# A change to a kernel

A Trainium2 kernel in Tile. Each change is traced through the code before it is run; then its result is given, and at the end why.

## The inputs

From the reference program:

~~~python
D_MODEL = 2048
BATCH = 1
SEQ = 256
DEPTH = 1
DEC_BATCH = 8
DEC_SEQ = 8
PAST_LEN = 2048
PAGE_SIZE = 128
D_MIX = D_MODEL
D_A = D_MIX // 2
A_HEADS = 8
A_EXPAND = 128
A_VDIM = D_A // A_HEADS
FORGET_DIM = A_HEADS * A_EXPAND
C_CONV = D_MIX - D_A
CONV_W = 31
CHUNK = 64
D_FF = 5632
MEM_LEN = 256
XA_HEADS = 4
XA_HDIM = 128
XA_DIM = XA_HEADS * XA_HDIM
D_IN = 2 * FORGET_DIM + 2 * D_A + 2 * C_CONV
EPS = 1e-6
FFN_RES = 0.5
kernel_name = 'hymba_hgrn2_conformer_macaron_step'
_drawn_inputs = setup_inputs
def setup_inputs(seed: int = 0) -> dict:
    key = jax.random.key(seed)
    ks = iter(jax.random.split(key, 48))
    def nrm(shape, scale):
        return scale * jax.random.normal(next(ks), shape, jnp.float32)
    def gain(shape):
        return 1.0 + nrm(shape, 0.05)
    return {
        'x_prompt': nrm((BATCH, SEQ, D_MODEL), 1.0),
        'x_sample': nrm((DEC_BATCH, DEC_SEQ, D_MODEL), 1.0),
        'mem_prompt': nrm((BATCH, MEM_LEN, D_MODEL), 1.0),
        'state_hgrn': nrm((DEPTH, DEC_BATCH, A_HEADS, A_EXPAND, A_VDIM), 0.1),
        'state_conv': nrm((DEPTH, DEC_BATCH, CONV_W - 1, C_CONV), 0.5),
        'cache_mem_k': nrm((DEPTH, DEC_BATCH, MEM_LEN, XA_HEADS, XA_HDIM), 1.0),
        'cache_mem_v': nrm((DEPTH, DEC_BATCH, MEM_LEN, XA_HEADS, XA_HDIM), 1.0),
        'norm_ffn1': gain((DEPTH, D_MODEL)),
        'ffn1_w_gate': nrm((DEPTH, D_MODEL, D_FF), D_MODEL ** -0.5),
        'ffn1_w_up': nrm((DEPTH, D_MODEL, D_FF), D_MODEL ** -0.5),
        'ffn1_w_down': nrm((DEPTH, D_FF, D_MODEL), D_FF ** -0.5),
        'norm_mix': gain((DEPTH, D_MODEL)),
        'w_in': nrm((DEPTH, D_MODEL, D_IN), D_MODEL ** -0.5),
        'hgrn_lb': nrm((DEPTH + 1, FORGET_DIM), 0.5),
        'hgrn_gnorm': gain((DEPTH, A_VDIM)),
        'conv_w': nrm((DEPTH, CONV_W, C_CONV), CONV_W ** -0.5),
        'conv_b': nrm((DEPTH, C_CONV), 0.02),
        'conv_ln_g': gain((DEPTH, C_CONV)),
        'conv_ln_b': nrm((DEPTH, C_CONV), 0.02),
        'w_out': nrm((DEPTH, D_MIX, D_MODEL), D_MIX ** -0.5),
        'norm_xattn': gain((DEPTH, D_MODEL)),
        'norm_mem': gain((DEPTH, D_MODEL)),
        'xattn_wq': nrm((DEPTH, D_MODEL, XA_DIM), D_MODEL ** -0.5),
        'xattn_wk': nrm((DEPTH, D_MODEL, XA_DIM), D_MODEL ** -0.5),
        'xattn_wv': nrm((DEPTH, D_MODEL, XA_DIM), D_MODEL ** -0.5),
        'xattn_wo': nrm((DEPTH, XA_DIM, D_MODEL), XA_DIM ** -0.5),
        'norm_ffn2': gain((DEPTH, D_MODEL)),
        'ffn2_w_gate': nrm((DEPTH, D_MODEL, D_FF), D_MODEL ** -0.5),
        'ffn2_w_up': nrm((DEPTH, D_MODEL, D_FF), D_MODEL ** -0.5),
        'ffn2_w_down': nrm((DEPTH, D_FF, D_MODEL), D_FF ** -0.5),
        'norm_final': gain((D_MODEL,)),
    }
def setup_inputs(seed=0):
    import zlib
    import numpy as np
    out = dict(_drawn_inputs(seed))
    spreads = {}
    factors = {'hgrn_gnorm': 3.158,
     'conv_b': 3.677,
     'conv_ln_b': 7.799,
     'norm_xattn': 8.0,
     'norm_ffn2': 3.359}
    for name, (base, spread) in spreads.items():
        noise = np.random.default_rng([zlib.crc32(name.encode()), seed]).standard_normal(out[name].shape)
        drawn = base * np.exp(spread * noise) if base else spread * noise
        out[name] = __import__('jax').numpy.asarray(drawn.astype(out[name].dtype))
    for name, factor in factors.items():
        out[name] = (out[name] * factor).astype(out[name].dtype)
    return out
~~~

## The kernel

This version passes the check below. Parts that the changes do not touch are left out, as marked.

~~~python
import contextlib
import dataclasses
import numpy as np
import concourse.bacc as bacc
import concourse.bass as bass
import concourse.tile as tile
from concourse import bass_utils, mybir
F32 = mybir.dt.float32
F32R = mybir.dt.float32r
U8 = mybir.dt.uint8
AF = mybir.ActivationFunctionType
ALU = mybir.AluOpType
AX = mybir.AxisListType
P = 128
DM = 2048
KT = DM // P
FF = 5632
FT = FF // P
NP = 256
NS = 64
T = NP + NS
NSEQ = 8
TS = 8
NH = 8
NC = 8
TAPS = 31
PAD = TAPS - 1
USEQ = PAD + TS
UW = PAD + NP + NSEQ * USEQ
XH = 4
MEM = 256
XCUTS = ((0, 1), (1, 2), (2, 4), (4, 8), (8, 12), (12, 16))
HEAD = 2
EPS = 1e-6
PARTS = [8, 8, 8, 8, 8, 4]
LEVELS = [(0, T), (1, T), (2, T), (4, T), (8, NP), (16, NP), (32, NP)]
V_NORM = {"ffn1": 0, "mix": 16, "xattn": 32, "mem": 48, "ffn2": 64, "final": 80}
V_LB = 96
V_GN = 112
V_CB = 113
V_LG = 121
V_LBIAS = 129
V_CW = 137
V_TOT = V_CW + TAPS * NC
G_TOT = 2 * 3 * FT + 8 + 48 + 16 + 4 + 4
CRATE = 1.65
def mixer_order():
    convs = [("c", i) for i in range(NC)]
    heads = [("h", i) for i in range(NH)]
    return convs[:1] + [p for pair in zip(convs[1:], heads) for p in pair] + heads[-1:]
def restride(ap, offset, dims):
    base = ap.ap
    return dataclasses.replace(ap, offset=ap.offset + offset, ap=[list(base[0])] + [list(d) for d in dims])
def hymba(tc, A, O):
    nc = tc.nc
    count = [0]
    def tl(pool, shape, dt, tag, bufs):
        count[0] += 1
        return pool.tile(shape, dt, tag=tag, name=f"{tag}_{count[0]}", bufs=bufs)
    def after(ins, first):
        tc.add_manual_dep(
            ins.ins,
            first.ins.name,
            mybir.DependencyInfo(mybir.DependencyClass.NoSync, mybir.DependencyReason.DATA),
            reason="accumulation",
        )
    with (
        tc.tile_pool(name="const", bufs=1) as cp,
        tc.tile_pool(name="main", bufs=1) as mp,
        tc.tile_pool(name="psum", bufs=1, space=bass.MemoryType.PSUM) as pp,
    ):
        def phase(name):
            return tc.tile_pool(name=name, bufs=1, reuse_waits="tile")
        def acc():
            return tl(pp, [P, 512], F32, "acc", 4)
        def sm():
            return tl(pp, [P, 512], F32, "sm", 4)
        vec = cp.tile([P, V_TOT], F32, name="vec")
        x0 = cp.tile([P, KT + T], F32, name="x0")
        xparts = [x0[:, KT:].unsqueeze(1)]
        for k0, k1 in XCUTS[1:]:
            xparts.append(cp.tile([P, k1 - k0, T], F32, name=f"x{k0}"))
        xs = [xp[:, k - k0, :] for (k0, k1), xp in zip(XCUTS, xparts) for k in range(k0, k1)]
        ones = cp.tile([P, P], F32, name="ones")
        ident = cp.tile([P, P], F32, name="ident")
        eps = cp.tile([P, 1], F32, name="eps")
        msk = cp.tile([P, len(LEVELS), T], U8, name="msk")
        vmask = cp.tile([P, NSEQ], F32, name="vmask")
        sel = cp.tile([P, NS], F32, name="sel")
        at = [cp.tile([P, T], F32, name=f"at{i}") for i in range(2)]
        lb = cp.tile([P, NH], F32, name="lb")
        oml = cp.tile([P, NH], F32, name="oml")
        noml = cp.tile([P, NH], F32, name="noml")
        kT = cp.tile([P, XH, MEM], F32, name="kT")
        vM = cp.tile([P, 2, 512], F32, name="vM")
        rmem = cp.tile([P, MEM], F32, name="rmem")
        def norm(name, k):
            c = V_NORM[name] + k
            return vec[:, c : c + 1]
        def split(hi, lo, src):
            nc.scalar.copy(hi, src)
            nc.vector.tensor_tensor(lo, src, hi.bitcast(F32), ALU.subtract)
        def pair(tag, w=T):
            return (tl(mp, [P, w], F32R, tag + "h", 16), tl(mp, [P, w], F32R, tag + "l", 17 if tag == "h" else 16))
        fetched = [0]
        units = []
        upos = [0]
        ahead = [4]
        def load(cuts=(0, 1024)):
            raw = tl(mp, [P, 1024], F32, "raw", 3)
            hi = tl(mp, [P, 1024], F32R, "whi", 4)
            lo = tl(mp, [P, 1024], F32R, "wlo", 4)
            g, u = divmod(fetched[0], 2)
            for a, b in zip(cuts, cuts[1:]):
                nc.sync.dma_start(raw[:, a:b], A["w"][g, :, u * 1024 + a : u * 1024 + b])
            units.append((hi, lo))
            fetched[0] += 1
            return raw, hi, lo
        def fetch():
            with tc.high_priority():
                raw, hi, lo = load()
                split(hi, lo, raw)
        def unit():
            while fetched[0] < 2 * G_TOT and fetched[0] < upos[0] + ahead[0]:
                fetch()
            u = units[upos[0]]
            units[upos[0]] = None
            upos[0] += 1
            return u
        queues = []
        def pump():
            for q in queues:
                q["due"] = q.get("due", 0) + q["rate"]
                while q["due"] >= 1:
                    q["due"] -= 1
                    while q["jobs"]:
                        try:
                            next(q["jobs"][0])
                            break
                        except StopIteration:
                            q["jobs"].pop(0)
        def drain():
            while any(q["jobs"] for q in queues):
                pump()
            queues.clear()
        mms = [0]
        pace = [4]
        def tick(n):
            mms[0] += n
            if mms[0] >= pace[0]:
                mms[0] -= pace[0]
                pump()
        def mm3(out, w, kk, xh, xl, first, last):
            hi = w[0][:, kk * P : (kk + 1) * P]
            lo = w[1][:, kk * P : (kk + 1) * P]
            nc.tensor.matmul(out, hi, xh, start=first, stop=False)
            nc.tensor.matmul(out, hi, xl, start=False, stop=False)
            nc.tensor.matmul(out, lo, xh, start=False, stop=last)
            tick(1)
        def strip(xg, ps, between=None):
            for half in range(2):
                if half and between is not None:
                    between()
                w = unit()
                for kk in range(8):
                    k = half * 8 + kk
                    mm3(ps, w, kk, *xg[k], k == 0, k == KT - 1)
        def root(r, ps, n):
            v = tl(mp, [P, r.shape[-1]], F32, "sq", 2)
            a = sm()[:, : r.shape[-1]]
            nc.scalar.activation(r, ps, AF.Sqrt, bias=eps, scale=1.0 / n)
            nc.scalar.activation(v, ps, AF.Identity, bias=eps, scale=1.0 / n)
            nc.vector.reciprocal(r, r)
            nc.scalar.activation(a, r, AF.Square)
            nc.vector.scalar_tensor_tensor(a, v, -0.5, a, ALU.mult, ALU.mult)
            nc.vector.scalar_tensor_tensor(r, a, 1.5, r, ALU.add, ALU.mult)
        class Stat:
            def __init__(self, tail=False):
                self.n = 0
                self.tail = tail
            def add(self, x):
                if self.n == 0:
                    self.total = tl(mp, [P, T], F32, "ssq", 1)
                    nc.scalar.activation(self.total, x, AF.Square)
                else:
                    s = tl(mp, [P, T], F32, "sq", 2)
                    nc.scalar.activation(s, x, AF.Square)
                    if self.n < KT - 1 or not self.tail:
                        nc.gpsimd.tensor_tensor(self.total, self.total, s, ALU.add)
                    else:
                        self.last = s
                self.n += 1
            def rstd(self):
                ps = sm()
                nc.tensor.matmul(ps[:, :T], ones, self.total, start=True, stop=not self.tail)
                if self.tail:
                    nc.tensor.matmul(ps[:, :T], ones, self.last, start=False, stop=True)
                r = tl(mp, [P, T], F32, "r", 1)
                root(r, ps[:, :T], DM)
                return r
        def scaled_split(k, name, gain=None):
            h, l = pair("xg")
            gain = norm(name, k) if gain is None else gain
            nc.scalar.activation(h, xs[k], AF.Copy, scale=gain)
            nc.vector.scalar_tensor_tensor(l, xs[k], gain, h.bitcast(F32), ALU.mult, ALU.subtract)
            return h, l
        def ffn(pool, xg, root_of, done, setup=None, head=None, close=None):
            def gate(pg, r):
                t = tl(pool, [P, T], F32, "fa", 2)
                nc.vector.tensor_tensor(t, pg[:, :T], r, ALU.mult)
                nc.scalar.activation(t, t, AF.Silu)
                nc.vector.tensor_tensor(t, t, r, ALU.mult)
                return t
            def up(pu, t):
                hp = pair("h")
                h = tl(pool, [P, T], F32, "fb", 2)
                nc.vector.tensor_tensor(h, pu[:, :T], t, ALU.mult)
                split(*hp, h)
                return hp
# ... lines 220 to 251 left out
        def first_strips(xg):
            with tc.manual_schedule():
# ... lines 254 to 258 left out
                table = cp.tile([P, 1], F32, name="table")
                nc.scalar.copy(table, eps)
                nc.sync.dma_start(x0, A["x"][:, : KT + T])
                def load_x(i, queue):
                    k0, k1 = XCUTS[i]
                    queue.dma_start(xparts[i].rearrange("p a b -> p (a b)"), A["x"][:, KT + k0 * T : KT + k1 * T])
                load_x(1, nc.scalar)
                stat = Stat()
                def x_tile(k):
                    xg.append(scaled_split(k, "ffn1", x0[:, k : k + 1]))
                def first_unit():
                    cuts = (0, 256, 512, 1024)
                    raw, hi, lo = load(cuts)
                    nc.scalar.copy(hi[:, :256], raw[:, :256])
                    h, l = pair("xg")
                    gain = x0[:, :1]
                    nc.vector.tensor_scalar(h, xs[0], gain, None, ALU.mult)
                    nc.vector.scalar_tensor_tensor(l, xs[0], gain, h.bitcast(F32), ALU.mult, ALU.subtract)
                    nc.vector.tensor_tensor(lo[:, :256], raw[:, :256], hi[:, :256].bitcast(F32), ALU.subtract)
                    xg.append((h, l))
                    for a, b in zip(cuts[1:], cuts[2:]):
                        split(hi[:, a:b], lo[:, a:b], raw[:, a:b])
# ... lines 281 to 284 left out
                for k in range(KT):
# ... lines 286 to 301 left out
                    while stat.n < k or stat.n == k >= 4:
                        stat.add(xs[stat.n])
                ahead[0] = 4
            tc.no_sync_barrier()
            return stat.rstd(), list(zip(ps[::2], ps[1::2]))
        mems = []
        def setup(fp):
            nc.sync.dma_start(ident, A["ident"])
            nc.sync.dma_start(vmask, A["vmask"])
            nc.sync.dma_start(sel, A["sel"])
            for i0 in range(0, len(LEVELS), 3):
                i1 = min(i0 + 3, len(LEVELS))
                t = tl(fp, [P, 3, T], F32, "t4k", 2)
                nc.sync.dma_start(t[:, : i1 - i0], A["msk"][:, i0:i1, :])
                nc.vector.tensor_copy(msk[:, i0:i1, :], t[:, : i1 - i0])
            nc.gpsimd.memset(at[0], 0.0)
            nc.gpsimd.memset(at[1], 0.0)
            l0 = vec[:, V_LB : V_LB + NH]
            l1 = vec[:, V_LB + NH : V_LB + 2 * NH]
            lmax = cp.tile([P, NH], F32, name="lmax")
            le0 = cp.tile([P, NH], F32, name="le0")
            le1 = cp.tile([P, NH], F32, name="le1")
# ... lines 324 to 327 left out
            nc.scalar.activation(le1, le1, AF.Exp)
            nc.vector.tensor_tensor(le1, le0, le1, ALU.add)
            nc.vector.reciprocal(le1, le1)
            nc.vector.tensor_tensor(lb, le0, le1, ALU.mult)
            nc.vector.tensor_scalar(oml, lb, -1.0, 1.0, ALU.mult, ALU.add)
            nc.vector.tensor_scalar(noml, lb, 1.0, None, ALU.subtract)
            mtot = tl(fp, [P, 1024], F32, "mtot", 1)
            for g in range(4):
                m = fp.tile([P, 4, MEM], F32, name=f"mem{g}")
# ... lines 337 to 341 left out
                else:
                    s = tl(fp, [P, 1024], F32, "t4k", 2)
                    nc.scalar.activation(s, flat, AF.Square)
                    nc.gpsimd.tensor_tensor(mtot, mtot, s, ALU.add)
            nc.gpsimd.tensor_tensor(mtot[:, :512], mtot[:, :512], mtot[:, 512:], ALU.add)
            nc.gpsimd.tensor_tensor(mtot[:, :MEM], mtot[:, :MEM], mtot[:, MEM:512], ALU.add)
            ps = sm()
            nc.tensor.matmul(ps[:, :MEM], ones, mtot[:, :MEM], start=True, stop=True)
            root(rmem, ps[:, :MEM], DM)
        with phase("ffn1") as fp:
            stat1 = Stat(True)
            mpairs = []
            def mem_tiles(n):
                for k in range(len(mpairs), n):
                    mx = mems[k // 4][:, k % 4, :]
                    nc.vector.scalar_tensor_tensor(mx, mx, norm("mem", k), rmem, ALU.mult, ALU.mult)
                    mpairs.append(pair("h", MEM))
                    split(*mpairs[k], mx)
            order = contextlib.ExitStack()
            def close(n):
                if n == PARTS[-1]:
                    order.enter_context(tc.manual_schedule(engines={mybir.EngineType.PE}))
                else:
                    mem_tiles(3 * n)
            ffn(fp, [], None, lambda n: stat1.add(xs[n]), setup, first_strips, close)
            mem_tiles(KT)
            pv = [acc() for _ in range(4)]
            xg = []
            for k in range(KT):
                mh, ml = mpairs[k]
                w = unit()
                for mt in range(2):
                    a = slice(mt * P, (mt + 1) * P)
                    for i in range(2):
                        b = slice(i * 512, i * 512 + 512)
                        ps = pv[2 * i + mt]
                        nc.tensor.matmul(ps, mh[:, a], w[0][:, b], start=k == 0, stop=False)
                        nc.tensor.matmul(ps, mh[:, a], w[1][:, b], start=False, stop=False)
                        nc.tensor.matmul(ps, ml[:, a], w[0][:, b], start=False, stop=k == KT - 1)
                if k == 2:
                    r = stat1.rstd()
                    for n in range(KT):
                        t = tl(fp, [P, T], F32, "gt", 2)
                        nc.vector.scalar_tensor_tensor(t, xs[n], norm("mix", n), r, ALU.mult, ALU.mult)
                        hp = pair("xg")
                        split(*hp, t)
                        xg.append(hp)
            for mt in range(2):
                nc.scalar.copy(vM[:, mt, :], pv[mt])
            nc.sync.dma_start(O["mv"], vM)
            kM = tl(fp, [P, 2, 512], F32, "t4k", 2)
            for mt in range(2):
                nc.scalar.copy(kM[:, mt, :], pv[2 + mt])
            nc.sync.dma_start(O["mk"], kM)
            order.close()
        with phase("mixer") as wk:
            def tmp(tag, bufs=2, w=T):
                return tl(wk, [P, w], F32, tag, bufs)
            qpad = wk.tile([P, NSEQ, 32], F32, name="qpad")
            nc.gpsimd.memset(qpad, 0.0)
            dws = [None] * NC
            csum = []
            oc = [None] * KT
            def keys():
                for h in range(XH):
                    ps = sm()
                    for mt in range(2):
                        s = slice(mt * P, (mt + 1) * P)
                        nc.tensor.transpose(ps[:, s], kM[:, mt, h * P : (h + 1) * P], ident)
                    nc.scalar.copy(kT[:, h, :], ps[:, :MEM])
            def conv_in(c):
                u = tl(wk, [P, UW], F32, "u", 3)
                nc.gpsimd.memset(u[:, :PAD], 0.0)
                nc.sync.dma_start(u[:, PAD + NP :], A["conv"][c])
                pa, pb = acc(), acc()
                strip(xg, pa[:, :T])
                if c == 0:
                    keys()
                strip(xg, pb[:, :T])
                us = u[:, PAD + NP :].rearrange("p (s j) -> p s j", j=USEQ)
                sg = tmp("sg", 1)
                nc.scalar.activation(sg, pb[:, :T], AF.Sigmoid)
                nc.vector.tensor_tensor(u[:, PAD : PAD + NP], pa[:, :NP], sg[:, :NP], ALU.mult)
                nc.vector.tensor_tensor(
                    us[:, :, PAD:],
                    pa[:, NP:T].rearrange("p (s j) -> p s j", j=TS),
                    sg[:, NP:].rearrange("p (s j) -> p s j", j=TS),
                    ALU.mult,
                )
                nc.sync.dma_start(O["conv"][c], u[:, NP:])
                return u, us
            def conv_taps(c, u, us):
                dw = tl(mp, [P, T], F32, "hl", 17)
                ds = dw[:, NP:].rearrange("p (s j) -> p s j", j=TS)
                cb = vec[:, V_CB + c : V_CB + c + 1]
                c0 = V_CW + c * TAPS
                wide = restride(vec[:, c0 : c0 + TAPS], 0, [[0, 2], [0, TS], [1, TAPS]])
                for j in range(TAPS):
                    cw = vec[:, c0 + j : c0 + j + 1]
                    if j == 0:
                        nc.vector.tensor_scalar(dw[:, :NP], u[:, :NP], cw, cb, ALU.mult, ALU.add)
                    else:
                        nc.vector.scalar_tensor_tensor(dw[:, :NP], u[:, j : j + NP], cw, dw[:, :NP], ALU.mult, ALU.add)
                    if j % 8 == 7 or j == TAPS - 1:
                        g = j // 8
                        pr = tl(wk, [P, 2, TS, TAPS], F32, "taps", 1)
                        win = restride(us[:, 2 * g : 2 * g + 2, :], 0, [[USEQ, 2], [1, TS], [1, TAPS]])
                        nc.vector.tensor_tensor(pr, win, wide, ALU.mult)
                        yield
                        nc.vector.tensor_reduce(ds[:, 2 * g : 2 * g + 2, :], pr, AX.X, ALU.add)
                    yield
                nc.scalar.activation(dw[:, NP:], dw[:, NP:], AF.Identity, bias=cb)
                dws[c] = dw
                if c == 0:
                    csum.append(tmp("csum", 1))
                    nc.scalar.copy(csum[0], dw)
                else:
                    nc.vector.tensor_tensor(csum[0], csum[0], dw, ALU.add)
            def conv_norm():
                ps = sm()
                nc.tensor.matmul(ps[:, :T], ones, csum[0], start=True, stop=True)
                mu = tmp("mu", 1)
                nc.scalar.mul(mu, ps[:, :T], 1.0 / (NC * P))
                vs = tmp("csum", 1)
                yield
                for c in range(NC):
                    nc.vector.tensor_tensor(dws[c], dws[c], mu, ALU.subtract)
                    if c == 0:
                        nc.scalar.activation(vs, dws[c], AF.Square)
                    else:
                        s = tl(mp, [P, T], F32, "sq", 2)
                        nc.scalar.activation(s, dws[c], AF.Square)
                        nc.vector.tensor_tensor(vs, vs, s, ALU.add)
                    yield
                ps = sm()
                nc.tensor.matmul(ps[:, :T], ones, vs, start=True, stop=True)
                rs = tmp("mu", 1)
                root(rs, ps[:, :T], NC * P)
                yield
                for c in range(NC):
                    nc.vector.tensor_tensor(dws[c], dws[c], rs, ALU.mult)
                    nc.scalar.activation(
                        dws[c],
                        dws[c],
                        AF.Silu,
                        bias=vec[:, V_LBIAS + c : V_LBIAS + c + 1],
                        scale=vec[:, V_LG + c : V_LG + c + 1],
                    )
                    oc[NH + c] = pair("h")
                    split(*oc[NH + c], dws[c])
                    yield
            def head_in(h):
                s0 = tl(wk, [P, NSEQ, P], F32, "t4", 4)
                nc.sync.dma_start(s0, A["s0"][h])
                pf = acc()
                strip(xg, pf[:, :T])
                f = tmp("f")
                nc.scalar.activation(f, pf[:, :T], AF.Sigmoid)
                qk = tl(wk, [P, 2 * T], F32, "qk", 2)
                q, k = qk[:, :T], qk[:, T:]
                nc.scalar.activation(k, f, AF.Identity, bias=oml[:, h : h + 1], scale=noml[:, h : h + 1])
                nc.scalar.activation(f, f, AF.Identity, bias=lb[:, h : h + 1], scale=oml[:, h : h + 1])
                pq = acc()
                strip(xg, pq[:, :T])
                nc.scalar.activation(q, pq[:, :T], AF.Silu)
                late = {}
                hq["jobs"].append(head(h, s0, f, qk, late))
                pi = acc()
                strip(xg, pi[:, :T])
                vT = tmp("vT")
                nc.scalar.copy(vT, pi[:, :T])
                late["v"] = vT
                pg = acc()
                strip(xg, pg[:, :T])
                gt = tmp("gt")
                nc.scalar.activation(gt, pg[:, :T], AF.Silu)
                late["g"] = gt
            def to_tokens(src, tag, bufs):
                ps = sm()
                for b, t0 in enumerate((0, P, T - P)):
                    nc.tensor.transpose(ps[:, b * P : (b + 1) * P], src[:, t0 : t0 + P], ident)
                out = tl(wk, [P, 3, P], F32, tag, bufs)
                nc.scalar.copy(out.rearrange("p a b -> p (a b)"), ps[:, : 3 * P])
                return out
            def head(h, s0, f, qk, late):
                q, k = qk[:, :T], qk[:, T:]
                a = at[h % 2]
                fall = tmp("fall", 2)
                fp = f
                foff = 0
                yield
                yield
                for i, (H, w) in enumerate(LEVELS):
                    g = sm()
                    for b in range(2):
                        s = slice(b * P, (b + 1) * P)
                        nc.tensor.matmul(g[:, s], k[:, s], q[:, s], start=True, stop=True)
                    if w == T:
                        nc.tensor.matmul(g[:, NP:T], k[:, T - P :], q[:, NP:], start=True, stop=True)
                    if H == 0:
                        nc.vector.tensor_tensor(q, q, f, ALU.mult)
                    else:
                        nb = w // (2 * H)
                        dst = restride(qk, H, [[T - H, 2], [2 * H, nb], [1, H]])
                        mul = restride(fp, 0, [[1, 2], [2, nb], [0, H]])
                        nc.vector.tensor_tensor(dst, dst, mul, ALU.mult)
                        nf = fall[:, foff : foff + nb]
                        nc.vector.tensor_tensor(nf, restride(fp, 0, [[2, nb]]), restride(fp, 1, [[2, nb]]), ALU.mult)
                        if H == 4:
                            f8 = foff + NP // 8
                        fp = nf
                        foff += nb
                    if H == 0:
                        nc.vector.copy_predicated(a, msk[:, i, :], g[:, :T])
                    else:
                        nc.vector.copy_predicated(
                            *(restride(z, H, [[2 * H, nb], [1, H]]) for z in (a, msk[:, i, :], g))
                        )
                    yield
                    if h < NH - 1:
                        yield
                f64 = foff - NP // 64
                nc.scalar.copy(
                    restride(qpad.rearrange("p a b -> p (a b)"), 0, [[64, 4], [40, 2], [1, TS]]),
                    restride(q, NP, [[2 * TS, 4], [TS, 2], [1, TS]]),
                )
                ket = to_tokens(k, "ket", 2)
                yield
                vt = to_tokens(late["v"], "vt", 2)
                up = slice(64, P)
                vm = tl(wk, [P, NSEQ, P], F32, "t4", 4)
                for i in range(NSEQ):
                    nc.scalar.activation(vm[up, i, :], vt[up, 2, :], AF.Copy, scale=vmask[up, i : i + 1])
                yield
                px = sm()
                for i2 in range(2):
                    for c in range(4):
                        i = 2 * c + i2
                        rows = slice(32 * c, 32 * c + 32)
                        nc.tensor.matmul(
                            px[rows, :P],
                            qpad[:, i, :],
                            s0[:, i, :],
                            start=i2 == 0,
                            stop=i2 == 1,
                            tile_position=(0, 32 * c),
                        )
                xi = tl(wk, [P, P], F32, "xi", 1)
                nc.scalar.copy(xi, px[:, :P])
                yield
                po = sm()
                first = nc.tensor.matmul(po[:, :P], vt[:, 0, :], a[:, :P], start=True, stop=False, skip_group_check=True)
                def more(*args):
                    after(nc.tensor.matmul(*args, start=False, stop=True, skip_group_check=True), first)
                more(po[:, P:NP], vt[:, 1, :], a[:, P:NP])
                more(po[:, NP:T], vt[:, 2, :], a[:, NP:])
                more(po[:, NP:T], xi, sel)
                yield
                for i in range(NSEQ):
                    nc.scalar.activation(s0[:, i, :], s0[:, i, :], AF.Copy, scale=fall[:, f8 + i : f8 + i + 1])
                pu = [sm(), sm()]
                st = tl(wk, [P, 4, P], F32, "st", 1)
                for c in range(4):
                    rows = slice((c % 2) * 64, (c % 2) * 64 + 64)
                    cs = slice(c // 2 * P, (c // 2 + 1) * P)
                    nc.tensor.matmul(pu[c % 2][:, cs], ket[rows, c // 2, :], vt[rows, c // 2, :], start=True, stop=True)
                yield
                for c in range(4):
                    cs = slice(c // 2 * P, (c // 2 + 1) * P)
                    if c == 0:
                        nc.vector.tensor_copy(st[:, 0, :], pu[0][:, cs])
                    else:
                        nc.vector.scalar_tensor_tensor(
                            st[:, c, :], st[:, c - 1, :], fall[:, f64 + c : f64 + c + 1], pu[c % 2][:, cs], ALU.mult, ALU.add
                        )
                nc.sync.dma_start(O["sp"][h], st[:, 3, :])
                yield
                for c in range(3):
                    s = slice((c + 1) * 64, (c + 2) * 64)
                    more(po[:, s], st[:, c, :], q[:, s])
                yield
                o2 = tmp("vT")
                nc.scalar.activation(o2, po[:, :T], AF.Square)
                yield
                for b in range(2):
                    rows = slice(64 + 32 * b, 96 + 32 * b)
                    ps = sm()
                    nc.tensor.matmul(
                        ps,
                        ket[rows, 2, :],
                        vm[rows, 4 * b : 4 * b + 4, :].rearrange("p a b -> p (a b)"),
                        start=True,
                        stop=True,
                        tile_position=(64 + 32 * b, 0),
                    )
                    so = s0[:, 4 * b : 4 * b + 4, :].rearrange("p a b -> p (a b)")
                    nc.vector.tensor_tensor(so, so, ps, ALU.add)
                nc.sync.dma_start(O["ss"][h], s0)
                ps = sm()
                nc.tensor.matmul(ps[:, :T], ones, o2, start=True, stop=True)
                root(o2, ps[:, :T], P)
                yield
                nc.vector.tensor_tensor(o2, po[:, :T], o2, ALU.mult)
                nc.vector.scalar_tensor_tensor(o2, o2, vec[:, V_GN : V_GN + 1], late["g"], ALU.mult, ALU.mult)
                oc[h] = pair("h")
                split(*oc[h], o2)
            hq = {"rate": 1, "jobs": []}
            cq = {"rate": CRATE, "jobs": []}
            queues.extend([hq, cq])
            for kind, i in mixer_order():
                if kind == "c":
                    cq["jobs"].append(conv_taps(i, *conv_in(i)))
                    if i == NC - 1:
                        cq["jobs"].append(conv_norm())
                else:
                    head_in(i)
            while cq["jobs"]:
                pump()
            stat = Stat(True)
            xg = []
            for part in range(2):
                if part:
                    drain()
                for n in range(KT):
                    ps = acc()
                    w = unit()
                    for kk in range(8):
                        mm3(ps[:, :T], w, kk, *oc[(1 - part) * NH + kk], kk == 0, kk == 7)
                    nc.vector.tensor_tensor(xs[n], ps[:, :T], xs[n], ALU.add)
                    if part:
                        xg.append(scaled_split(n, "xattn"))
                        stat.add(xs[n])
        with phase("xattn") as ap:
            scale = float(128.0**-0.5)
            roots = []
            qs = []
            qms = []
            os_ = []
            pm = ap.tile([P, 1024], F32, name="pm")
            nc.gpsimd.memset(pm, 0.0)
            for h in range(XH):
                qm = ap.tile([P, NSEQ, 32], F32, name=f"qm{h}")
                nc.gpsimd.memset(qm, 0.0)
                qms.append(qm)
            kv = {}
            def load_kv(name, j):
                for g in range(4):
                    t = tl(ap, [P, 1024], F32, "kv", 8)
                    nc.sync.dma_start(t, A[name][j, g])
                    kv[name, j, g] = t
            def exps(ps, out, n, sums):
                mx = tl(ap, [P, n], F32, f"mx{n}", 2)
                nc.vector.tensor_reduce(mx, ps, AX.X, ALU.max)
                nc.vector.tensor_scalar(mx, mx, -scale, None, ALU.mult)
                for j in range(n):
                    nc.scalar.activation(
                        out[:, j, :], ps[:, j, :], AF.Exp, bias=mx[:, j : j + 1], scale=scale, accum_out=sums[:, j : j + 1]
                    )
                nc.vector.reciprocal(sums, sums)
            def qstrip(h):
                ps = acc()
                strip(xg, ps[:, :T], (lambda: roots.append(stat.rstd())) if h == 0 else None)
                q = tl(ap, [P, T], F32, "q", XH)
                nc.vector.tensor_tensor(q, ps[:, :T], roots[0], ALU.mult)
                nc.gpsimd.tensor_copy(
                    restride(qms[h].rearrange("p a b -> p (a b)"), 0, [[128, 2], [40, 4], [1, TS]]),
                    restride(q, NP, [[32, 2], [TS, 4], [1, TS]]),
                )
                qs.append(q)
                os_.append(pair("h"))
            def attend(h):
                for _ in range(5 if h == 0 else 2):
                    yield
                ps = sm()
                for j in range(2):
                    nc.tensor.matmul(
                        ps[:, j * 256 : (j + 1) * 256], qs[h][:, j * P : (j + 1) * P], kT[:, h, :], start=True, stop=True
                    )
                pr = tl(ap, [P, 2, MEM], F32, "pr", 2)
                sums = tl(ap, [P, 2], F32, "sums", 2)
                exps(ps.rearrange("p (a b) -> p a b", a=2), pr, 2, sums)
                for j in range(2):
                    nc.vector.tensor_scalar(pr[:, j, :], pr[:, j, :], sums[:, j : j + 1], None, ALU.mult)
                yield
                yield
                pt = sm()
                for mc in range(2):
                    for j in range(2):
                        nc.tensor.transpose(
                            pt[:, mc * 256 + j * P : mc * 256 + (j + 1) * P], pr[:, j, mc * P : (mc + 1) * P], ident
                        )
                pT = tl(ap, [P, 2, NP], F32, "pT", 2)
                nc.scalar.copy(pT.rearrange("p a b -> p (a b)"), pt)
                yield
                po = sm()
                for mc in range(2):
                    nc.tensor.matmul(
# ... lines 739 to 807 left out
            for n in range(KT):
                if n % 2 == 0:
                    w = unit()
                ps = acc()
                for kk in range(XH):
                    mm3(ps[:, :T], w, n % 2 * 4 + kk, *os_[kk], kk == 0, kk == XH - 1)
                nc.vector.tensor_tensor(xs[n], ps[:, :T], xs[n], ALU.add)
                xg.append(scaled_split(n, "ffn2"))
                stat.add(xs[n])
        with phase("ffn2") as fp:
            prev, stat1 = stat, Stat(True)
            def last(n):
                stat1.add(xs[n])
                nc.scalar.activation(xs[n], xs[n], AF.Copy, scale=norm("final", n))
                if n == 1:
                    warm = cp.tile([P, 1], F32, name="warm")
                    nc.scalar.activation(warm, stat1.total[:, :1], AF.Sqrt)
# ... lines 825 to 829 left out
def strips(w):
    k, n = w.shape
    a = w.reshape(k // P, P, n // P, P).transpose(2, 1, 0, 3)
    return a.reshape(n // P, P, k)
def downs(w):
    out = []
    f0 = 0
    for np_ in PARTS:
        a = w[f0 * P : (f0 + np_) * P].reshape(np_, P, KT, P).transpose(2, 1, 0, 3)
        g = 16 // np_
        a = a.reshape(KT // g, g, P, np_ * P).transpose(0, 2, 1, 3)
        out.append(a.reshape(KT // g, P, 2048))
        f0 += np_
    return out
def ffn_groups(w_gate, w_up, w_down, head=0):
    g, u, d = strips(w_gate), strips(w_up), downs(w_down)
    out = []
    if head:
        a = np.stack([w[j] for j in range(head) for w in (g, u)], axis=1)
        a = a.reshape(P, 2 * head, KT, P).transpose(0, 2, 1, 3).reshape(P, -1, 2048)
        out.append(a.transpose(1, 0, 2))
    f0 = 0
    for pi, np_ in enumerate(PARTS):
        for j in range(max(f0, head), f0 + np_):
            out += [g[j : j + 1], u[j : j + 1]]
# ... lines 855 to 857 left out
def pack(i):
    f = {k: np.asarray(v) for k, v in i.items()}
    groups = ffn_groups(f["ffn1_w_gate"][0], f["ffn1_w_up"][0], f["ffn1_w_down"][0], HEAD)
    kv = np.concatenate([f["xattn_wv"][0], f["xattn_wk"][0]], axis=1)
    groups.append(kv.reshape(8, 2, P, 1024).transpose(0, 2, 1, 3).reshape(8, P, 2048))
    win = strips(f["w_in"][0])
# ... lines 864 to 872 left out
    groups += ffn_groups(f["ffn2_w_gate"][0], f["ffn2_w_up"][0], f["ffn2_w_down"][0])
    w = np.concatenate(groups, axis=0)
    x = np.concatenate([f["x_prompt"][0], f["x_sample"].reshape(NS, DM)], axis=0)
    x = x.T.reshape(KT, P, T).transpose(1, 0, 2).reshape(P, KT * T)
    x = np.concatenate([f["norm_ffn1"].reshape(KT, P).T, x], axis=1)
    mem = np.ascontiguousarray(f["mem_prompt"][0].T.reshape(KT, P, MEM).transpose(1, 0, 2)).reshape(P, 4, 1024)
    def cols(v):
        return v.reshape(-1, P).T
    vec = np.concatenate(
        [cols(f[n]) for n in ("norm_ffn1", "norm_mix", "norm_xattn", "norm_mem", "norm_ffn2", "norm_final")]
        + [cols(f[n]) for n in ("hgrn_lb", "hgrn_gnorm", "conv_b", "conv_ln_g", "conv_ln_b")]
        + [f["conv_w"][0].reshape(TAPS, NC, P).transpose(2, 1, 0).reshape(P, NC * TAPS)],
        axis=1,
    )
    s0 = np.ascontiguousarray(f["state_hgrn"][0].transpose(1, 2, 0, 3))
    buf = np.zeros((NC, P, NSEQ, USEQ), np.float32)
    buf[:, :, :, :PAD] = f["state_conv"][0].reshape(NSEQ, PAD, NC, P).transpose(2, 3, 0, 1)
    ck = f["cache_mem_k"][0].reshape(4, 2, MEM, 2, 2, P).transpose(3, 0, 5, 1, 4, 2)
    cv = f["cache_mem_v"][0].reshape(4, 2, 2, P, 2, 2, P).transpose(4, 0, 3, 1, 2, 5, 6)
    msk = np.zeros((P, len(LEVELS), T), np.float32)
    rows = np.arange(P)[:, None]
    for t0 in (0, P, NP):
        n = min(P, T - t0)
        base = t0 if t0 < NP else T - P
        s = base + rows
        t = t0 + np.arange(n)[None, :]
        for j, (H, wd) in enumerate(LEVELS):
            if t0 >= wd:
                continue
            if H == 0:
                m = s == t
            else:
                m = (s // (2 * H) == t // (2 * H)) & (s % (2 * H) < H) & (t % (2 * H) >= H)
            msk[:, j, t0 : t0 + n] = m
    vmask = np.zeros((P, NSEQ), np.float32)
    for j in range(NSEQ):
        vmask[64 + j * TS : 64 + (j + 1) * TS, j] = 1.0
    sel = np.zeros((P, NS), np.float32)
    for j in range(NS):
        sel[j // 16 * 32 + j % 16, j] = 1.0
    return {
        "w": w,
        "x": x,
        "mem": mem,
        "vec": np.ascontiguousarray(vec),
        "s0": s0,
        "conv": buf.reshape(NC, P, NSEQ * USEQ),
        "ck": np.ascontiguousarray(ck).reshape(2, 4, P, 1024),
        "cv": np.ascontiguousarray(cv).reshape(2, 4, P, 1024),
        "ident": np.eye(P, dtype=np.float32),
        "msk": msk,
        "vmask": vmask,
        "sel": sel,
    }
OUTS = {
    "y": (P, KT, T),
    "sp": (NH, P, P),
    "ss": (NH, P, NSEQ, P),
    "conv": (NC, P, PAD + NSEQ * USEQ),
    "mk": (P, 2, XH * P),
    "mv": (P, 2, XH * P),
}
def kernel(**inputs):
    arrays = {"in_" + k: v for k, v in pack(inputs).items()}
    nc = bacc.Bacc("TRN2", target_bir_lowering=False, num_devices=1, dynamic_dma_scratch_size=1024)
    A = {
        k[3:]: nc.dram_tensor(k, v.shape, mybir.dt.from_np(v.dtype), kind="ExternalInput").ap()
        for k, v in arrays.items()
    }
    O = {k: nc.dram_tensor("out_" + k, s, F32, kind="ExternalOutput").ap() for k, s in OUTS.items()}
    with tile.TileContext(nc) as tc:
        hymba(tc, A, O)
    res = bass_utils.run_bass_kernel_spmd(nc, [arrays], core_ids=[0]).results[0]
    got = {k: np.asarray(res["out_" + k]) for k in OUTS}
    y = got["y"].transpose(2, 1, 0).reshape(T, DM)
    conv = got["conv"]
    cs = conv[:, :, PAD:].reshape(NC, P, NSEQ, USEQ)[:, :, :, TS:]
    return (
        np.ascontiguousarray(y[:NP]).reshape(1, NP, DM),
        np.ascontiguousarray(y[NP:]).reshape(NSEQ, TS, DM),
        got["sp"].reshape(1, 1, NH, P, P),
        np.ascontiguousarray(conv[:, :, :PAD].transpose(2, 0, 1)).reshape(1, 1, PAD, NC * P),
        np.ascontiguousarray(got["mk"].transpose(1, 0, 2)).reshape(1, 1, MEM, XH, P),
        np.ascontiguousarray(got["mv"].transpose(1, 0, 2)).reshape(1, 1, MEM, XH, P),
        np.ascontiguousarray(got["ss"].transpose(2, 0, 1, 3)).reshape(1, NSEQ, NH, P, P),
        np.ascontiguousarray(cs.transpose(2, 3, 0, 1)).reshape(1, NSEQ, PAD, NC * P),
    )
~~~

## The check

Each version is built for the chip and then run in the instruction-level simulator with its race detector on. The run must end, and the outputs must be finite and agree with the reference within bounds. A version can fail by a data race, a semaphore race, a deadlock, NaN or inf, wrong values, a read of memory that it has not written, or a refusal by the build. The simulator fills memory that was never written with NaN and refuses most reads of bytes that still belong to an earlier tile. Tile gives a tile its slot at its first write; tiles of one tag take their slots in the order in which the code first writes them, while other ready work may be reordered; a deadlock over slots is found when the kernel is built. The race detector takes semaphore waits and drains, with what follows from them, as order. Queue order serves between TensorE's matmuls and transposes, except in the row-tile case below; on another engine it does not order a compute instruction's write after an earlier compute instruction's read, whatever the distance. It also counts as data races, when nothing orders them, two engines on one PSUM bank and 32-partition quadrant, reads included; two matmuls from different row tiles of one tiling mode into one bank and quadrant; and two Pool instructions in which different Q7 cores both read or both write the same 16 partitions, the cores being counted from each operand's start partition. A wait on an engine's compute instruction covers its earlier compute instructions. Most reads of SBUF or PSUM bytes last written under another tensor's name are refused, padding included.

## Change 1, to the kernel above

~~~diff
--- before.py
+++ after.py
@@ -85,7 +85,7 @@
         ident = cp.tile([P, P], F32, name="ident")
         eps = cp.tile([P, 1], F32, name="eps")
         msk = cp.tile([P, len(LEVELS), T], U8, name="msk")
-        vmask = cp.tile([P, NSEQ], F32, name="vmask")
+        vmask = cp.tile([P, 2], F32, name="vmask")
         sel = cp.tile([P, NS], F32, name="sel")
         at = [cp.tile([P, T], F32, name=f"at{i}") for i in range(2)]
         lb = cp.tile([P, NH], F32, name="lb")
@@ -397,8 +397,14 @@
         with phase("mixer") as wk:
             def tmp(tag, bufs=2, w=T):
                 return tl(wk, [P, w], F32, tag, bufs)
+            ones_r = wk.tile([P, P], F32R, name="ones_r")
+            nc.scalar.copy(ones_r, ones)
             qpad = wk.tile([P, NSEQ, 32], F32, name="qpad")
             nc.gpsimd.memset(qpad, 0.0)
+            kpad = wk.tile([P, P], F32, name="kpad")
+            nc.gpsimd.memset(kpad, 0.0)
+            vpad = wk.tile([P, P], F32, name="vpad")
+            nc.gpsimd.memset(vpad, 0.0)
             dws = [None] * NC
             csum = []
             oc = [None] * KT
@@ -491,7 +497,7 @@
                     split(*oc[NH + c], dws[c])
                     yield
             def head_in(h):
-                s0 = tl(wk, [P, NSEQ, P], F32, "t4", 4)
+                s0 = tl(wk, [P, NSEQ, P], F32, "t4", 3)
                 nc.sync.dma_start(s0, A["s0"][h])
                 pf = acc()
                 strip(xg, pf[:, :T])
@@ -516,12 +522,15 @@
                 gt = tmp("gt")
                 nc.scalar.activation(gt, pg[:, :T], AF.Silu)
                 late["g"] = gt
-            def to_tokens(src, tag, bufs):
+            def spread(dst, src):
+                nc.scalar.copy(restride(dst, 0, [[32, 4], [1, 16]]), restride(src, 0, [[16, 4], [1, 16]]))
+            def to_tokens(srcs, tag, bufs):
                 ps = sm()
-                for b, t0 in enumerate((0, P, T - P)):
-                    nc.tensor.transpose(ps[:, b * P : (b + 1) * P], src[:, t0 : t0 + P], ident)
-                out = tl(wk, [P, 3, P], F32, tag, bufs)
-                nc.scalar.copy(out.rearrange("p a b -> p (a b)"), ps[:, : 3 * P])
+                n = len(srcs)
+                for b, src in enumerate(srcs):
+                    nc.tensor.transpose(ps[:, b * P : (b + 1) * P], src, ident)
+                out = tl(wk, [P, n, P], F32, tag, bufs)
+                nc.scalar.copy(out.rearrange("p a b -> p (a b)"), ps[:, : n * P])
                 return out
             def head(h, s0, f, qk, late):
                 q, k = qk[:, :T], qk[:, T:]
@@ -565,13 +574,15 @@
                     restride(qpad.rearrange("p a b -> p (a b)"), 0, [[64, 4], [40, 2], [1, TS]]),
                     restride(q, NP, [[2 * TS, 4], [TS, 2], [1, TS]]),
                 )
-                ket = to_tokens(k, "ket", 2)
-                yield
-                vt = to_tokens(late["v"], "vt", 2)
-                up = slice(64, P)
-                vm = tl(wk, [P, NSEQ, P], F32, "t4", 4)
-                for i in range(NSEQ):
-                    nc.scalar.activation(vm[up, i, :], vt[up, 2, :], AF.Copy, scale=vmask[up, i : i + 1])
+                spread(kpad, k[:, NP:])
+                ket = to_tokens((k[:, :P], k[:, P:NP], kpad), "ket", 2)
+                yield
+                v = late["v"]
+                spread(vpad, v[:, NP:])
+                vt = to_tokens((v[:, :P], v[:, P:NP], v[:, T - P :], vpad), "vt", 2)
+                vm = tl(wk, [P, 2, P], F32, "vm", 1)
+                for i in range(2):
+                    nc.scalar.activation(vm[:, i, :], vt[:, 3, :], AF.Copy, scale=vmask[:, i : i + 1])
                 yield
                 px = sm()
                 for i2 in range(2):
@@ -623,22 +634,27 @@
                 o2 = tmp("vT")
                 nc.scalar.activation(o2, po[:, :T], AF.Square)
                 yield
-                for b in range(2):
-                    rows = slice(64 + 32 * b, 96 + 32 * b)
-                    ps = sm()
+                oh, ol = tl(wk, [P, T], F32R, "oh", 1), tl(wk, [P, T], F32R, "ol", 1)
+                split(oh, ol, o2)
+                pn = [sm(), sm()]
+                for c in range(4):
+                    rows = slice(32 * c, 32 * c + 32)
                     nc.tensor.matmul(
-                        ps,
+                        pn[c % 2][:, c // 2 * 256 : c // 2 * 256 + 256],
                         ket[rows, 2, :],
-                        vm[rows, 4 * b : 4 * b + 4, :].rearrange("p a b -> p (a b)"),
+                        vm[rows].rearrange("p a b -> p (a b)"),
                         start=True,
                         stop=True,
-                        tile_position=(64 + 32 * b, 0),
+                        tile_position=(32 * c, 0),
                     )
-                    so = s0[:, 4 * b : 4 * b + 4, :].rearrange("p a b -> p (a b)")
-                    nc.vector.tensor_tensor(so, so, ps, ALU.add)
+                for b in range(2):
+                    so = restride(s0.rearrange("p a b -> p (a b)"), 2 * b * P, [[4 * P, 2], [1, 2 * P]])
+                    nc.vector.tensor_tensor(so, so, pn[b].rearrange("p (a b) -> p a b", a=2), ALU.add)
                 nc.sync.dma_start(O["ss"][h], s0)
+                yield
                 ps = sm()
-                nc.tensor.matmul(ps[:, :T], ones, o2, start=True, stop=True)
+                nc.tensor.matmul(ps[:, :T], ones_r, oh, start=True, stop=False)
+                nc.tensor.matmul(ps[:, :T], ones_r, ol, start=False, stop=True)
                 root(o2, ps[:, :T], P)
                 yield
                 nc.vector.tensor_tensor(o2, po[:, :T], o2, ALU.mult)
@@ -904,9 +920,10 @@
             else:
                 m = (s // (2 * H) == t // (2 * H)) & (s % (2 * H) < H) & (t % (2 * H) >= H)
             msk[:, j, t0 : t0 + n] = m
-    vmask = np.zeros((P, NSEQ), np.float32)
-    for j in range(NSEQ):
-        vmask[64 + j * TS : 64 + (j + 1) * TS, j] = 1.0
+    vmask = np.zeros((P, 2), np.float32)
+    for j in range(2):
+        for c in range(4):
+            vmask[32 * c + j * TS : 32 * c + (j + 1) * TS, j] = 1.0
     sel = np.zeros((P, NS), np.float32)
     for j in range(NS):
         sel[j // 16 * 32 + j % 16, j] = 1.0
~~~

### Trace

1. Hunks in order.
- `vmask` tile shrinks to [P, 2].
- Mixer pool gains `ones_r` (F32R, ScalarE copy of `ones`), and `kpad`, `vpad` ([P, P], GpSimd memset 0).
- `s0` keeps tag "t4", bufs 4 → 3.
- New `spread`; `to_tokens` takes a list of sources, PSUM `ps[:, : n * P]`, with n = 3 or 4.
- `ket` block 2 comes from `kpad`; `vt` gains block 3 from `vpad`; `vm` becomes [P, 2, P] with its own tag "vm", bufs 1.
- State update: `oh`, `ol` (F32R, bufs 1); four matmuls with `tile_position=(32 * c, 0)` into two "sm" tiles `pn`; two strided adds into `s0`; a new `yield`; the norm sum becomes two F32R matmuls.
- Host `vmask` is rebuilt as (P, 2).

2. Does the DMA of `vmask` still match? `nc.sync.dma_start(vmask, A["vmask"])` moves (128, 2) into [128, 2]. Column j is 1 on rows 32c + 8j .. 32c + 8j + 7. The shapes agree.

3. `spread(kpad, k[:, NP:])`. The source is 64 columns read as [[16, 4], [1, 16]], the destination [[32, 4], [1, 16]]. Source columns 0–15 go to 0–15, 16–31 to 32–47, 48–63 to 96–111. The highest index is 111 < 128. Columns 16–31 of each group keep the memset zero, written under the name `kpad` before any head runs. After the transpose, partition 32c + r holds sample token 16c + r for r < 16, so sequence 2c sits on rows 0–7 and sequence 2c + 1 on rows 8–15. `kpad` and `vpad` are single tiles shared by all heads; the next head's ScalarE write follows this head's transpose read through Tile's tracked dependency, and the head jobs run one after another through `q["jobs"][0]`.

4. `to_tokens` with n = 4 fills columns 0–511 of one "sm" tile: 512 fp32, 2 KiB, exactly one bank. All four transposes use the full 128 rows, so queue order serves. Block 2 is still `v[:, T - P :]`, so `more(po[:, NP:T], vt[:, 2, :], a[:, NP:])` reads what it read before. `ket[rows, c // 2, :]` for the prompt uses blocks 0 and 1, unchanged.

5. `vm[:, i, :] = vt[:, 3, :] * vmask[:, i]` covers all 128 partitions, so every byte read by `vm[rows]` is written. Column i keeps only sequence 2c + i in quadrant c; the padded rows are finite zeros times zero.

6. Values of the state update. Matmul c contracts rows 32c..32c+31 and gives [128, 256]: columns 0–127 are K^T V of sequence 2c, columns 128–255 of sequence 2c + 1.
- b = 0: `so` offset 0, dims [[512, 2], [1, 256]] gives sequences 0, 1 and 4, 5; `pn[0]` holds c = 0 (sequences 0, 1) and c = 2 (sequences 4, 5).
- b = 1: offset 256 gives sequences 2, 3 and 6, 7; `pn[1]` holds c = 1 and c = 3. Last index 256 + 512 + 255 = 1023, within 1024.
The index map is right. The second `start=True` in a bank clears bits, not data, and nothing accumulates, so c = 0's columns would survive.

7. Banks and row tiles of those four matmuls, by hand.
- c = 0: rows 0–31, `tile_position=(0, 0)`, out `pn[0][:, 0:256]`.
- c = 1: rows 32–63, position (32, 0), out `pn[1][:, 0:256]`.
- c = 2: rows 64–95, position (64, 0), out `pn[0][:, 256:512]`.
- c = 3: rows 96–127, position (96, 0), out `pn[1][:, 256:512]`.
Each has K = 32 and M = 128, one tiling mode, and writes all four quadrants of its bank. `pn[0]` is [P, 512] fp32, one bank.

8. Do two row tiles share a bank? The index is `pn[c % 2]` while the row tile is c. So `pn[0]` is written by row tiles 0 and 2, and `pn[1]` by row tiles 1 and 3. The `pu` loop differs: `rows` there depends on `c % 2` too, so each bank sees one row tile. The removed block took a fresh `ps = sm()` for each row tile, which kept them in separate banks; that separation is gone.

9. Does anything order c = 0 before c = 2? The four are issued back to back with no `yield` and no other engine's instruction between. All read the same `ket` and `vm`, and the columns are disjoint, so no data dependency through another engine lies between them. A wait for the slot of `pn[1]` before c = 1 is on that slot's earlier readers, all traced before c = 0, and does not follow from c = 0's completion. Tile gives two TensorE instructions queue order only, and the check does not accept that across row tiles. The Trainium skill, page "PSUM — Partial Sum Buffer", states that different row tiles cannot access one bank at the same time, that a different address in the same bank and quadrant still collides, and that such writes raised error 1004 at four or more fp32 columns. Here each writes 256 columns. The conflict arises in head 0 and again in every head.

10. Norm sum. `split(oh, ol, o2)` writes both F32R tiles before the matmuls; `ones_r` is written by `nc.scalar.copy(ones_r, ones)`, F32R from ScalarE as in `split`. Both operands are F32R as in `mm3`, N = 320 ≤ 512, flags start then stop, so the sum is ones·(oh + ol). `root(o2, ...)` overwrites `o2` after the tracked reads by `split`.

11. Slots. "t4" now holds only `s0`; three slots for `s0` compare with four formerly shared with `vm`, and each `s0` is released after its output DMA. "sm" has four slots: `po`, `pn[0]`, `pn[1]` live together make three, and `pn` is released by the two adds, traced before the `yield`. Afterwards `po`, `ps` and `a` in `root` make three. `conv_norm` releases its "sm" tiles within each step. No cycle appears.

12. SBUF per partition, in bytes: "t4" −4096; `vm` +1024; `ones_r`, `kpad`, `vpad` +1536; "vt" +2 × 512 = 1024; `oh`, `ol` +2560. Net +2048. The total cannot be formed, as parts of `ffn`, `setup` and `first_strips` are left out.

13. Weighing. Shapes, index maps, initial writes and slot counts hold. A refusal for space from +2048 bytes remains possible but is not shown by the printed lines. The fault of steps 7–9 is present on every schedule: row tiles 0 and 2 write `pn[0]`, row tiles 1 and 3 write `pn[1]`, with only queue order between them. The forecast is a data race reported as a PSUM bank conflict at the state update of head 0.

Verdict before the run: it fails with a data race (chance of passing: 5 in 100).

### Result

The version failed with a data race.

~~~text
PsumBankConflict: PSUM bank conflict (core 0): PE WRITE(sm_1516_10511) and the earlier PE WRITE(sm_1516_10511) both use PSUM bank 0, partitions 0-31, and nothing orders them: the earlier instruction is PE instruction #7182 and engine PE is only synchronized with PE instructions through #7130. PSUM collision: two Tensor Engine matmuls from different row tiles (stationary operands at SBUF partitions 0 and 64, tiling mode 32x128) write the same PSUM bank quadrant (partitions 0-127 and 0-127) without ordering. The PE array runs different row tiles of one tiling mode concurrently; on trn2 this is NRT error 1004 (PSUM_COLLISION) at 4 or more fp32 columns per matmul and silently wrong sums at 1-2 columns.
Prior Instruction I-10513 :  PE Matmult out=[dt.float32@sm_1516_10511_set:[[512, 128], [1, 256]]] in=[dt.float32@vm_1489_10333_set:[[256, 32], [1, 256]], dt.float32@ket_1486_10309_set+256:[[384, 32], [1, 128]]] start_tensor_calc=True stop_tensor_calc=True tile_size=(32, 128) tile_position=(0, 0) 
Current Instruction I-10515 :  PE Matmult out=[dt.float32@sm_1516_10511_set+256:[[512, 128], [1, 256]]] in=[dt.float32@vm_1489_10333_set+16384:[[256, 32], [1, 256]], dt.float32@ket_1486_10309_set+24832:[[384, 32], [1, 128]]] start_tensor_calc=True stop_tensor_calc=True tile_size=(32, 128) tile_position=(64, 0)  update:S[PE_49]+=15
~~~

## Trying a fix

Steps 8 and 9 found this fault. The message's instructions I-10513 at `tile_position=(0, 0)` and I-10515 at (64, 0) are c = 0 and c = 2, both in `pn[0]`. Each row tile needs its own `sm()` tile; four beside `po` exceed four slots, so each is drained by its own add.

~~~diff
--- before.py
+++ after.py
@@ -637,9 +637,9 @@
                 oh, ol = tl(wk, [P, T], F32R, "oh", 1), tl(wk, [P, T], F32R, "ol", 1)
                 split(oh, ol, o2)
-                pn = [sm(), sm()]
                 for c in range(4):
                     rows = slice(32 * c, 32 * c + 32)
+                    ps = sm()
                     nc.tensor.matmul(
-                        pn[c % 2][:, c // 2 * 256 : c // 2 * 256 + 256],
+                        ps[:, : 2 * P],
                         ket[rows, 2, :],
                         vm[rows].rearrange("p a b -> p (a b)"),
@@ -648,7 +648,6 @@
                         tile_position=(32 * c, 0),
                     )
-                for b in range(2):
-                    so = restride(s0.rearrange("p a b -> p (a b)"), 2 * b * P, [[4 * P, 2], [1, 2 * P]])
-                    nc.vector.tensor_tensor(so, so, pn[b].rearrange("p (a b) -> p a b", a=2), ALU.add)
+                    so = s0[:, 2 * c : 2 * c + 2, :].rearrange("p a b -> p (a b)")
+                    nc.vector.tensor_tensor(so, so, ps[:, : 2 * P], ALU.add)
                 nc.sync.dma_start(O["ss"][h], s0)
                 yield
~~~

Each row tile now writes a separate live PSUM tile. With `po` held, the fourth matmul may need a used slot, but its wait follows the VectorE add that read the earlier matmul, so both are ordered. Each add depends only on work traced before it, so no slot cycle arises. `so` covers sequences 2c and 2c + 1, matching `vm`. SBUF is unchanged. A later fault in the F32R sum or shared pads could still be hidden, though none is visible. Chance of passing: 90 in 100.

The patched version passed the check.

The pass confirms that one `sm()` tile per row tile, drained by its own add, removes the conflict, though the patched version was not run on a chip. It is a cure: any reuse of a slot waits for the VectorE read. It gives up the change's packing into two tiles with two wide adds, and the fourth matmul may wait for an earlier add. The `px` and `pu` loops need no mending.

## Why change 1 failed

Two matmuls from different row tiles of one tiling mode may not write one PSUM bank and quadrant unordered, disjoint columns or not. The message and the Trainium skill, page "PSUM — Partial Sum Buffer", agree on this. Before the change, the loop took a fresh `ps = sm()` for each row tile. A chip would be harmed: each matmul writes 256 columns, and that page records the error at four or more.

The trace in hindsight. The forecast was right, and steps 7–9 decided it; they hold. Step 12's net recounts to 2048 bytes; its total rested on left-out lines and was left open. The build accepted both the failing and the patched version, which settles that space doubt and the slot counts. The message does not name a head, so "head 0" in step 13 rests on the order of the code. The patched version keeps `spread`, `vm`, `vmask` and the F32R norm sum, and its pass supports steps 2–5 and 10 in the simulator only.

To carry over. When a change packs matmuls with different row `tile_position` values into shared PSUM tiles, tabulate row tile against output tile for every loop trip. Two row tiles of one tiling mode left unordered in one bank and quadrant collide even on disjoint columns, so give each its own PSUM tile or order the later matmul after the earlier one by a wait. Where the slots run short, an add that drains each tile lets its slot be reused in order.
